# A change to a kernel

A Trainium2 kernel in raw Bass. Each change is traced through the code before it is run; then its result is given, and at the end why.

## The inputs

From the reference program:

~~~python
D_MODEL = 1024
BATCH = 1
SEQ = 256
DEPTH = 2
HEAD_DIM = 64
RMS_EPS = 1e-6
A_WIDTH = D_MODEL // 2
A_HEADS = A_WIDTH // HEAD_DIM
DECAY_LORA = 64
AAA_LORA = 64
GATE_LORA = 128
GN_EPS = 64e-5
B_WIDTH = D_MODEL // 2
B_GROUPS = 4
B_GROUP_DIM = B_WIDTH // B_GROUPS
CHUNK = 128
LN_EPS = 1e-5
OFF_K = A_WIDTH
OFF_V = 2 * A_WIDTH
OFF_W = 3 * A_WIDTH
OFF_A = OFF_W + DECAY_LORA
OFF_G = OFF_A + AAA_LORA
A_COLS = OFF_G + GATE_LORA
IN_COLS = A_COLS + 2 * B_WIDTH
Q_HEADS = D_MODEL // HEAD_DIM
KV_HEADS = 4
Q_PER_KV = Q_HEADS // KV_HEADS
WINDOW = 128
ROPE_THETA = 10000.0
QKV_COLS = (Q_HEADS + 2 * KV_HEADS) * HEAD_DIM
D_FF = 2816
N_EVEN = (DEPTH + 1) // 2
N_ODD = DEPTH // 2
kernel_name = "hybrid_rwkv7_gmlp_swa_macaron"
~~~

The reference program's inputs, by name, type and shape:

~~~text
x: float32 [1, 256, 1024]
positions: int32 [1, 256]
ffn1_norm: float32 [2, 1024]
ffn1_w_gate: float32 [2, 1024, 2816]
ffn1_w_up: float32 [2, 1024, 2816]
ffn1_w_down: float32 [2, 2816, 1024]
mix_norm: float32 [2, 1024]
ffn2_norm: float32 [2, 1024]
ffn2_w_gate: float32 [2, 1024, 2816]
ffn2_w_up: float32 [2, 1024, 2816]
ffn2_w_down: float32 [2, 2816, 1024]
ab_w_in: float32 [1, 1024, 2816]
ab_mu_shift: float32 [1, 1792]
rwkv_w0: float32 [1, 512]
rwkv_w_decay_up: float32 [1, 64, 512]
rwkv_a0: float32 [1, 512]
rwkv_w_aaa_up: float32 [1, 64, 512]
rwkv_w_gate_up: float32 [1, 128, 512]
rwkv_k_k: float32 [1, 512]
rwkv_k_a: float32 [1, 512]
rwkv_r_k: float32 [1, 8, 64]
rwkv_gn_gain: float32 [1, 512]
rwkv_gn_bias: float32 [1, 512]
sg_ln_gain: float32 [1, 512]
sg_ln_bias: float32 [1, 512]
sg_w_spatial: float32 [1, 4, 128, 128]
sg_b_spatial: float32 [1, 4, 128]
ab_w_out: float32 [1, 1024, 1024]
attn_w_qkv: float32 [1, 1024, 1536]
attn_b_qkv: float32 [1, 1536]
attn_q_norm: float32 [1, 64]
attn_k_norm: float32 [1, 64]
attn_sinks: float32 [1, 16]
attn_w_o: float32 [1, 1024, 1024]
attn_b_o: float32 [1, 1024]
~~~

## The kernel

This version passes the check below. Parts that the changes do not touch are left out, as marked.

~~~python
from contextlib import ExitStack
import concourse.bass as bass
from concourse import mybir
F32 = mybir.dt.float32
F32R = mybir.dt.float32r
I32 = mybir.dt.int32
ALU = mybir.AluOpType
ACT = mybir.ActivationFunctionType
AX = mybir.AxisListType.X
P = 128
D = 1024
T = 256
KD = D // P
# ... lines 14 to 16 left out
HD = 64
AH = 8
AW = 512
CT = AW // P
# ... lines 21 to 24 left out
QH = 16
# ... lines 26 to 48 left out
def build(nc, xT, gu_w, down_w, w_in, w_out, w_qkv, w_o, params, consts, positions, w_lora, w_gate,
          w_spatialT, b_spatial, out):
    with ExitStack() as ctx:
# ... lines 52 to 56 left out
        def S(name):
            if name not in sems:
                sems[name] = ctx.enter_context(nc.semaphore(name))
            return sems[name]
# ... lines 61 to 71 left out
        eps = sb("eps", [P, 4])
# ... lines 73 to 76 left out
        def at(name, off, shape, dt=F32):
            n = 4
            for s in shape[1:]:
                n *= s
            assert off % 32 == 0 and off + n <= room - 64, (name, off, n, room)
            return nc.alloc_sbuf_tensor_at(name, shape, dt, offset=base + off)
        KB = 1024
        TEMP = 0
        FREE = 8 * KB
        HOFF = FREE + (room - 64 - 8 * KB - 16 * KB - 44 * KB) // 32 * 32
        AHI = HOFF + 16 * KB
        ALO = AHI + 22 * KB
# ... lines 89 to 97 left out
        lin = [ps(f"lin{i}") for i in range(4)]
        mix = [ps(f"mix{i}") for i in range(4)]
        banks = mix + lin
        def pc(name, j=0, n=1, rows=slice(0, P)):
            return par[rows, PCOLS[name][0] + j:PCOLS[name][0] + j + n]
        def cc(name):
            a, n = CCOLS[name]
            return con[:, a:a + n]
        ident = cc("ident")
# ... lines 107 to 142 left out
        ETs = at("ETs", AHI + 14 * KB, [P, 3, CT, CH])
        Fs = at("Fs", ALO, [P, 3, CT, CH])
        ysum = at("ysum", HOFF, [P, CT, T])
        ysq = at("ysq", HOFF + 4 * KB, [P, CT, T])
        yst = at("yst", HOFF + 8 * KB, [P, 2, T])
        qz = at("qz", FREE, [P, 12, T])
        cosT = at("cosT", FREE + 12 * KB, [P, T])
# ... lines 150 to 165 stand in the diff
            full = (n1 - n0) // 4
            if full >= 2:
                with eng.Fori(0, full) as i:
# ... lines 169 to 176 left out
        GAIN_AFTER = {1: "mix_norm0", 3: "ffn2_norm0", 5: "ffn1_norm1", 7: "mix_norm1", 9: "ffn2_norm1"}
        NORM_NO = {-1: 1, 1: 2, 3: 3, 5: 4, 7: 5, 9: 6}
        HBASE = {-1: 0, 1: 8, 3: 16, 5: 24, 7: 32, 9: 40}
        def steps_to(n):
            return 4 + FIRST[n]
# ... lines 182 to 184 left out
        def _(sp):
            sp.dma_start(x[:, :, :], xT).then_inc(S("x_loaded"), 16)
            sp.dma_start(par[:, :], params).then_inc(S("params_loaded"), 16)
            srcs = {"gu": gu_w, "down": down_w, "w_in": w_in, "w_out": w_out, "qkv": w_qkv, "w_o": w_o}
            for n, (name, steps, tiles, inst) in enumerate(LINEARS):
                g0, src = FIRST[n], srcs[name]
                off = inst * steps if name in ("gu", "down") else 0
                def load(j, q, i):
                    slot = (g0 + q) % 4
                    if n > 0 or q >= 4:
                        sp.wait_ge(S("lo_done"), 2 * (g0 + j - 4) + 2)
# ... lines 196 to 198 left out
                if n == 0:
                    for j in range(4):
                        load(j, j, 0)
                    sp.dma_start(con[:, :], consts).then_inc(S("consts_loaded"), 16)
                    rounds(sp, 4, steps, load)
                else:
                    rounds(sp, 0, steps, load)
                if name == "w_in":
                    sp.wait_ge(S("evacuated"), steps_to(2))
                    sp.dma_start(wsT[:, :, :], w_spatialT).then_inc(S("spatial_loaded"), 16)
# ... lines 209 to 216 stand in the diff
            sp.wait_ge(S("stored"), 16)
        @block.scalar
        def _(act):
            link_at = [0]
            def link(ins):
                link_at[0] += 1
                ins.then_inc(S("act_link"), 1)
                act.wait_ge(S("act_link"), link_at[0])
            def split_hi(n, j, q, i=0):
# ... lines 226 to 228 left out
                for s in range(2):
# ... lines 230 to 233 left out
                    nc.scalar.activation(w_hi[:, (2 * (g0 + q) + s) % 4, 0:tiles * P],
                                         raw[:, slot, s * tiles * P:(s + 1) * tiles * P],
                                         ACT.Copy).then_inc(S("hi_done"), 1)
            def silu(n, j, q):
                m = KF * LINEARS[n][3] + j
                act.wait_ge(S("evacuated"), steps_to(n) + j + 1)
                act.wait_ge(S("act_made"), m + 1)
                nc.scalar.activation(sil[:, q % 2, :], pre[:, q % 2, 0, :], ACT.Silu).then_inc(S("silu_done"), 1)
            def new_h(n, k):
                m = HBASE[n] + k
                nc.scalar.activation(h_hi[:, k, :], x[:, k, :], ACT.Copy,
                                     scale=pc(GAIN_AFTER.get(n, "ffn1_norm0"), k)).then_inc(S("h_hi_done"), 1)
                if m >= 2:
                    act.wait_ge(S("sq_added"), m - 1)
                nc.scalar.activation(sq[:, k % 2, :], x[:, k, :], ACT.Square).then_inc(S("sq_done"), 1)
            def norm_root(no):
# ... lines 250 to 252 left out
                nc.scalar.activation(root[:, :], mix[0][:, 0:T], ACT.Sqrt, scale=1.0 / D,
                                     bias=eps[:, 0:1]).then_inc(S("root_done"), 1)
            def late(n, j, q):
# ... lines 256 to 258 left out
                elif n in GAIN_AFTER:
                    act.wait_ge(S("evacuated"), steps_to(n) + j + 1)
                    for k in ((j,) if name == "down" else (2 * j, 2 * j + 1)):
                        new_h(n, k)
                elif name == "w_in" and j == 3:
                    act.wait_ge(S("evacuated"), steps_to(n) + 4)
                    nc.scalar.activation(zz[:, 18:22, 1:T + 1], zz[:, 18:22, 1:T + 1], ACT.Gelu).then_inc(S("s_gelu"), 1)
                    nc.scalar.activation(zz[:, 14:18, 1:T + 1], zz[:, 14:18, 1:T + 1], ACT.Gelu).then_inc(S("u_gelu"), 1)
                elif name == "w_in" and j == 6:
                    act.wait_ge(S("s_centred"), 1)
                    nc.scalar.activation(gt[:, :, :], zz[:, 18:22, 1:T + 1], ACT.Square).then_inc(S("s_squared"), 1)
                elif name == "w_in" and j == 10:
                    act.wait_ge(S("s_var"), 1)
                    nc.scalar.activation(g_rstd[:, :], mix[1][:, T:2 * T], ACT.Sqrt, scale=1.0 / AW,
                                         bias=eps[:, 1:2]).then_inc(S("s_root"), 1)
                elif name == "qkv":
                    act.wait_ge(S("evacuated"), steps_to(n) + j + 1)
# ... lines 276 to 281 stand in the diff
                    nc.scalar.activation(zz[:, 18 + f, 1:T + 1], zz[:, 18 + f, 1:T + 1], ACT.Identity,
                                         scale=pc("ln_gain", f), bias=pc("ln_bias", f)).then_inc(S("s_normed"), 1)
                act.wait_ge(S("mixed"), ZA)
                nc.scalar.activation(th[0:64, :], zs[0:64, 12, :], ACT.Tanh).then_inc(S("tanh_done"), 1)
                for c in range(CT):
                    nc.scalar.activation(kq[:, c, :], zs[:, 4 + c, :], ACT.Copy, scale=pc("k_k", c)
                                         ).then_inc(S("kq_made"), 1)
                act.wait_ge(S("kq_made"), CT)
                nc.scalar.activation(cs[:, :, :], kq[:, :, :], ACT.Square).then_inc(S("kq_squared"), 1)
                nc.scalar.activation(sgx[:, :], zs[:, 13, :], ACT.Sigmoid).then_inc(S("gate_in"), 1)
                act.wait_ge(S("decay_up"), 1)
                for c in range(CT):
                    nc.scalar.activation(sd[:, c, :], lin[c // 2][:, (c % 2) * T:(c % 2 + 1) * T], ACT.Sigmoid,
                                         bias=pc("w0", c)).then_inc(S("sd_made"), 1)
                act.wait_ge(S("iclr_up"), 1)
                for c in range(CT):
                    nc.scalar.activation(ic[:, c, :], lin[2 + c // 2][:, (c % 2) * T:(c % 2 + 1) * T], ACT.Sigmoid,
                                         bias=pc("a0", c)).then_inc(S("ic_made"), 1)
# ... lines 300 to 302 left out
                for c in range(CT):
                    nc.scalar.activation(BT[:, c, :], ic[:, c, :], ACT.Identity, scale=pc("k_a", c),
                                         bias=kfb[:, c:c + 1]).then_inc(S("kf_made"), 1)
                act.wait_ge(S("kk_sums"), 1)
                nc.scalar.activation(root[:, :], mix[0][:, 0:T], ACT.Sqrt).then_inc(S("kk_root"), 1)
                act.wait_ge(S("cs_made"), 1)
                nc.scalar.activation(ep[:, :, :], cs[:, :, :], ACT.Exp, scale=-KAPPA).then_inc(S("ep_made"), 1)
                act.wait_ge(S("csm_made"), 1)
                nc.scalar.activation(sd[:, :, :], sd[:, :, :], ACT.Exp, scale=-KAPPA).then_inc(S("pprev_made"), 1)
                nc.scalar.activation(cs[:, :, :], cs[:, :, :], ACT.Exp, scale=KAPPA).then_inc(S("en_made"), 1)
                ev = [0]
                def copy(dst, src, wait, value, done):
                    act.wait_ge(S(wait), value)
                    ev[0] += 1
                    nc.scalar.activation(dst, src, ACT.Copy).then_inc(S(done), 1)
# ... lines 318 to 337 left out
                nc.scalar.activation(ysq[:, :, :], Yc[:, :, :], ACT.Square).then_inc(S("y_squared"), 1)
                act.wait_ge(S("y_var"), 1)
                nc.scalar.activation(yst[:, 0, :], mix[0][:, 0:T], ACT.Sqrt, scale=1.0 / HD,
                                     bias=eps[:, 2:3]).then_inc(S("y_root"), 1)
                act.wait_ge(S("y_scaled"), 2)
                for c in range(CT):
                    nc.scalar.activation(Yc[:, c, :], Yc[:, c, :], ACT.Identity, scale=pc("gn_gain", c),
                                         bias=pc("gn_bias", c)).then_inc(S("y_normed"), 1)
                for c in range(2):
                    act.wait_ge(S("y_gated"), c + 1)
# ... lines 348 to 383 stand in the diff
                    if it >= 2:
                        act.wait_ge(S("pv"), it - 1)
                    src = lin[b][:, :].rearrange("p (h k q) -> p h k q", h=2, k=2)
                    nc.scalar.activation(pT[:, b, :, 0:n + 1, :], src[:, :, 0:n + 1, :], ACT.Copy
                                         ).then_inc(S("pT_made"), 1)
                def heads(it):
                    n, c, b = it // 8, it % 8, it % 2
                    act.wait_ge(S("pv"), it + 1)
                    nc.scalar.activation(y_hi[:, c, n * P:(n + 1) * P], lin[2 + b][:, 0:P], ACT.Copy
                                         ).then_inc(S("o_hi_done"), 1)
                exps(0)
                for it in range(16):
                    if it + 1 < 16:
                        exps(it + 1)
# ... lines 398 to 403 stand in the diff
            for k in range(KD):
                new_h(-1, k)
            act.wait_ge(S("setup"), 1)
            for n, (name, steps, tiles, inst) in enumerate(LINEARS):
# ... lines 408 to 414 left out
                    norm_root(NORM_NO[n - 1])
                if name == "gu":
                    def step(j, q, i):
# ... lines 418 to 423 stand in the diff
                        late(n, j - 2, j - 2)
                if name in ("w_in", "qkv"):
                    for j in range(2):
                        late(n, steps - 2 + j, steps - 2 + j)
                    for j in range(2):
                        split_hi(n + 1, j, j)
                    (rwkv_gmlp if name == "w_in" else attention)()
        @block.vector
        def _(dve):
            link_at = [0]
            def link(ins):
                link_at[0] += 1
                ins.then_inc(S("dve_link"), 1)
                dve.wait_ge(S("dve_link"), link_at[0])
# ... lines 438 to 449 left out
            def scale_gu(n, j, q):
# ... lines 451 to 453 left out
                nc.vector.tensor_tensor(pre[:, q % 2, :, :], bank(n, q)[:, :].rearrange("p (a t) -> p a t", a=2),
                                        rB[:, :].unsqueeze(1).to_broadcast([P, 2, T]), ALU.mult
                                        ).then_inc(S("evacuated"), 1)
# ... lines 457 to 462 left out
            def late(n, j, q):
# ... lines 464 to 468 left out
                if name == "down":
                    nc.vector.scalar_tensor_tensor(out=x[:, j, :], in0=src[:, 0:T], scalar=0.5, in1=x[:, j, :],
                                                   op0=ALU.mult, op1=ALU.add).then_inc(S("evacuated"), 1)
                    if n in GAIN_AFTER:
                        new_h_lo(n, j)
                elif name in ("w_out", "w_o"):
                    if name == "w_o" and j == 0:
                        dve.wait_ge(S("b_o_added"), KD)
                    nc.vector.tensor_tensor(x[:, 2 * j:2 * j + 2, :], src[:, :].rearrange("p (a t) -> p a t", a=2),
                                            x[:, 2 * j:2 * j + 2, :], ALU.add).then_inc(S("evacuated"), 1)
                    new_h_lo(n, 2 * j)
                    new_h_lo(n, 2 * j + 1)
                else:
                    if name == "w_in":
                        f = 14 + 2 * j if j < 4 else 2 * (j - 4)
                        dst = zz[:, f:f + 2, 1:T + 1]
                    else:
                        dst = qz[:, 2 * j:2 * j + 2, :]
                    nc.vector.tensor_tensor(dst, src[:, :].rearrange("p (a t) -> p a t", a=2),
                                            rB[:, :].unsqueeze(1).to_broadcast([P, 2, T]), ALU.mult
                                            ).then_inc(S("evacuated"), 1)
# ... lines 490 to 506 left out
            def norm_factor(no):
                dve.wait_ge(S("root_done"), no)
                nc.vector.reciprocal(rB[:, :], root[:, :]).then_inc(S("norm_ready"), 1)
                dve.wait_ge(S("norm_ready"), no)
            def rwkv_gmlp():
# ... lines 512 to 518 left out
                nc.vector.tensor_tensor(wsT[:, :, :], wsT[:, :, :], cc("causal").unsqueeze(1).to_broadcast([P, 4, P]),
                                        ALU.mult).then_inc(S("ws_masked"), 1)
# ... lines 521 to 546 left out
                nc.vector.reciprocal(rB[:, :], root[:, :]).then_inc(S("kk_inv"), 1)
# ... lines 548 to 568 left out
                nc.vector.tensor_tensor(KT[:, :, :], zs[:, 4:8, :], cs[:, :, :], ALU.mult).then_inc(S("K_made"), 1)
                link(nc.vector.tensor_tensor(ic[:, :, :], ic[:, :, :], cs[:, :, :], ALU.mult))
                nc.vector.scalar_tensor_tensor(out=BT[:, :, :], in0=kq[:, :, :], scalar=-1.0, in1=ic[:, :, :],
                                               op0=ALU.mult, op1=ALU.mult).then_inc(S("B_made"), 1)
# ... lines 573 to 578 left out
                for m in range(2):
                    for half in range(2):
# ... lines 581 to 596 left out
                        for r, b in enumerate((mix[3], lin[2], mix[0])):
                            dve.wait_ge(S("z_t"), 5 * u4 + r + 1)
                            nc.vector.tensor_tensor(Zt[:, :, :], v3(b), Zt[:, :, :], ALU.add).then_inc(S("Z_made"), 1)
                            dve.wait_ge(S("Z_made"), 5 * u4 + r + 1)
                        for r, (bx, bz) in enumerate(((mix[2], mix[3]), (lin[1], lin[2]))):
# ... lines 602 to 604 left out
                            nc.vector.tensor_tensor(Zt[:, :, :], v3(bz), Zt[:, :, :], ALU.add).then_inc(S("Z_made"), 1)
                            dve.wait_ge(S("Z_made"), 5 * u4 + 4 + r)
                        dve.wait_ge(S("q_t"), u4 + 1)
                        nc.vector.tensor_tensor(AR[:, cs2, m, 1, :], mix[1][:, 0:2 * P].rearrange("p (c t) -> p c t", c=2),
                                                AR[:, cs2, m, 1, :], ALU.add).then_inc(S("Q_made"), 1)
                        for c2 in range(2):
# ... lines 611 to 614 left out
                            for u in range(4):
                                po, c = 64 * (u % 2), 2 * half + u // 2
                                nc.vector.tensor_tensor(
                                    ETs[po:po + 64, n, c, :], (mix[3], lin[0])[c2][po:po + 64, (u // 2) * CH:(u // 2 + 1) * CH],
                                    ident[po:po + 64, po:po + 64], ALU.add).then_inc(S("E_made"), 1)
# ... lines 620 to 650 left out
                nc.vector.reciprocal(yst[:, 1, :], yst[:, 0, :]).then_inc(S("y_inv"), 1)
                for c in range(2):
                    dve.wait_ge(S("y_spread"), c + 1)
                    nc.vector.tensor_tensor(Yc[:, 2 * c:2 * c + 2, :],
                                            lin[2 + c][:, :].rearrange("p (a t) -> p a t", a=2),
                                            Yc[:, 2 * c:2 * c + 2, :], ALU.mult).then_inc(S("y_scaled"), 1)
                dve.wait_ge(S("y_normed"), CT)
                link(nc.vector.tensor_tensor(Yc[:, :, :], Yc[:, :, :], bonus[:, :, :], ALU.add))
                for c in range(2):
                    dve.wait_ge(S("gate_up"), c + 1)
                    nc.vector.tensor_tensor(Yc[:, 2 * c:2 * c + 2, :],
                                            mix[1 + c][:, :].rearrange("p (a t) -> p a t", a=2),
                                            Yc[:, 2 * c:2 * c + 2, :], ALU.mult).then_inc(S("y_gated"), 1)
                for c in range(2):
                    dve.wait_ge(S("y_hi_done"), c + 1)
# ... lines 666 to 672 stand in the diff
                PI = 3.14159274101257
                dve.wait_ge(S("pos_loaded"), 16)
                link(nc.vector.tensor_copy(posf[:, :], posi[:, :]))
                link(nc.vector.tensor_scalar(posf[:, :], posf[:, :], pc("inv_freq"), None, ALU.mult))
                turns = posi[:, :].bitcast(F32)
                for dst, quarter in ((sinT, 0.0), (cosT, 0.25)):
                    link(nc.vector.tensor_scalar(turns, posf[:, :], 1.0 / 6.283185307179586, quarter, ALU.mult, ALU.add))
                    link(nc.vector.tensor_scalar(turns, turns, ROUND, -ROUND, ALU.add, ALU.add))
                    link(nc.vector.scalar_tensor_tensor(out=dst[:, :], in0=turns, scalar=-C1, in1=posf[:, :],
                                                        op0=ALU.mult, op1=ALU.add))
                    link(nc.vector.scalar_tensor_tensor(out=dst[:, :], in0=turns, scalar=-C2, in1=dst[:, :],
                                                        op0=ALU.mult, op1=ALU.add))
                    link(nc.vector.scalar_tensor_tensor(out=dst[:, :], in0=turns, scalar=-C3, in1=dst[:, :],
                                                        op0=ALU.mult, op1=ALU.add))
                    if quarter:
                        link(nc.vector.tensor_scalar(dst[:, :], dst[:, :], PI / 2, None, ALU.add))
# ... lines 689 to 741 stand in the diff
                    dve.wait_ge(S("o_hi_done"), it + 1)
                    nc.vector.tensor_tensor(y_lo[:, c, n * P:(n + 1) * P], lin[2 + b][:, 0:P],
# ... lines 744 to 752 stand in the diff
                heads_lo(14)
                heads_lo(15)
            for i, e in enumerate((RMS_EPS, LN_EPS, GN_EPS, 0.0)):
                nc.vector.memset(eps[:, i:i + 1], e).then_inc(S("setup_parts"), 1)
            nc.vector.memset(ones[:, :], 1.0).then_inc(S("setup"), 1)
            nc.vector.memset(root[:, :], 1.0).then_inc(S("evacuated"), 4)
# ... lines 759 to 762 left out
            for n, (name, steps, tiles, inst) in enumerate(LINEARS):
# ... lines 764 to 770 left out
                    norm_factor(NORM_NO[n - 1])
                if name == "gu":
                    def step(j, q, i):
# ... lines 774 to 783 stand in the diff
                    for j in range(2):
                        split_lo(n + 1, j, j)
                    (rwkv_gmlp if name == "w_in" else attention)()
# ... lines 787 to 789 left out
        def _(pool):
# ... lines 791 to 831 left out
            for n, (name, steps, tiles, inst) in enumerate(LINEARS):
# ... lines 833 to 837 left out
                elif name == "w_in":
                    pool.wait_ge(S("zz_zeroed"), 1)
                    for j in range(4, 11):
                        pool.wait_ge(S("evacuated"), steps_to(n) + j + 1)
# ... lines 842 to 846 left out
        def _(pe):
            mm = nc.tensor.matmul
# ... lines 849 to 859 left out
            def step(n, j, q, i=0):
                name, _, tiles, inst = LINEARS[n]
                g0 = FIRST[n]
                b = lin[(g0 + q) % 4]
                pe.wait_ge(S("evacuated"), g0 + j + 1)
                for s in range(2):
                    pe.wait_ge(S("lo_done"), 2 * (g0 + j) + s + 1)
                    sub = (2 * (g0 + q) + s) % 4
                    if name == "down":
                        ready = (lambda k: pe.wait_ge(S("a_ready"), KF * inst + k + 1)) if q == 0 else None
                        products(b[:, 0:T], sub, 0, tiles, a_hi, a_lo, s * tiles, s == 1, s == 0, ready)
                    elif name in ("w_out", "w_o"):
                        products(b[:, s * T:(s + 1) * T], sub, 0, tiles, y_hi, y_lo, 0, True, True, None)
                    else:
                        ready = (lambda k: pe.wait_ge(S("h_ready"), HBASE[n - 1] + k + 1)) if q == 0 and s == 0 else None
                        products(b[:, s * T:(s + 1) * T], sub, 0, tiles, h_hi, h_lo, 0, True, True, ready)
            def stats(no):
                pe.wait_ge(S("sq_added"), 8 * no)
                pe.wait_ge(S("setup"), 1)
                mm(mix[0][:, 0:T], ones[:, :], ssq[:, 0, :], start=True, stop=True).then_inc(S("stats_done"), 1)
# ... lines 880 to 890 left out
            def rwkv_gmlp():
                pe.wait_ge(S("consts_loaded"), 16)
                pe.wait_ge(S("evacuated"), steps_to(3))
# ... lines 894 to 1060 left out
                for c in range(CT):
                    ins = mm(mix[0][32 * c:32 * c + 32, 0:T], cc("pick"), ysq[:, c, :], start=True, stop=True)
                ins.then_inc(S("y_var"), 1)
                pe.wait_ge(S("y_inv"), 1)
                for c in range(2):
                    for a in range(2):
                        ins = mm(lin[2 + c][:, a * T:(a + 1) * T], cc("spread")[:, (2 * c + a) * P:(2 * c + a + 1) * P],
                                 yst[:, 1, :], start=True, stop=True)
# ... lines 1069 to 1123 stand in the diff
                    pe.wait_ge(S("pT_made"), it + 1)
                    if it >= 2:
                        pe.wait_ge(S("o_lo_done"), it - 1)
                    for p in range(2):
                        kv = 2 * (c // 4) + p
                        for k in range(n + 1):
                            ins = mm(lin[2 + b][64 * p:64 * p + 64, 0:P], v_tok[:, k, kv * HD:(kv + 1) * HD],
# ... lines 1131 to 1139 stand in the diff
                values(15)
                pe.wait_ge(S("o_lo_done"), 16)
            pe.wait_ge(S("setup"), 1)
            for n, (name, steps, tiles, inst) in enumerate(LINEARS):
                step(n, 0, 0)
                if n - 1 in NORM_NO:
                    stats(NORM_NO[n - 1])
                step(n, 1, 1)
                if name == "w_in":
                    for j in range(2, steps):
                        step(n, j, j)
                        during_w_in(j)
# ... lines 1152 to 1161 stand in the diff
    return AR[:, :, :, which, :]
def constants():
    import numpy as np
    c = np.zeros((P, NCON), np.float32)
    def put(name, a):
        c[:, CCOLS[name][0]:CCOLS[name][0] + CCOLS[name][1]] = a
    i, j = np.arange(P)[:, None], np.arange(P)[None, :]
    put("ident", i == j)
    put("head_ones", i // HD == j // HD)
    swap = np.zeros((P, P))
# ... lines 1172 to 1186 left out
    pick = np.zeros((P, 32))
# ... lines 1188 to 1190 left out
    spread = np.zeros((P, CT, P))
# ... lines 1192 to 1196 left out
def kernel(x, positions, ffn1_norm, ffn1_w_gate, ffn1_w_up, ffn1_w_down, mix_norm,
# ... lines 1198 to 1217 left out
    for wg, wu in ((ffn1_w_gate[0], ffn1_w_up[0]), (ffn2_w_gate[0], ffn2_w_up[0]),
                   (ffn1_w_gate[1], ffn1_w_up[1]), (ffn2_w_gate[1], ffn2_w_up[1])):
        g, u = tiles(wg, P), tiles(wu, P)
        gu.append(np.stack([g, u], 2).reshape(KF, P, 2 * KD * P))
    down = [tiles(w, P).reshape(KD, P, KF * P)
            for w in (ffn1_w_down[0], ffn2_w_down[0], ffn1_w_down[1], ffn2_w_down[1])]
    w_in = A(ab_w_in[0])
# ... lines 1225 to 1231 stand in the diff
    for layer in range(2):
        put(f"ffn1_norm{layer}", feature(ffn1_norm[layer]))
        put(f"mix_norm{layer}", feature(mix_norm[layer]))
        put(f"ffn2_norm{layer}", feature(ffn2_norm[layer]))
    for name, v in (("mu", ab_mu_shift), ("w0", rwkv_w0), ("a0", rwkv_a0), ("k_k", rwkv_k_k), ("k_a", rwkv_k_a),
                    ("r_k", rwkv_r_k), ("gn_gain", rwkv_gn_gain), ("gn_bias", rwkv_gn_bias), ("ln_gain", sg_ln_gain),
                    ("ln_bias", sg_ln_bias), ("b_o", attn_b_o)):
        put(name, feature(A(v)[0]))
    put("b_qkv", feature(A(attn_b_qkv)[0][qcols]))
    put("q_norm", np.tile(A(attn_q_norm)[0], 2)[:, None])
    put("k_norm", np.tile(A(attn_k_norm)[0], 2)[:, None])
# ... lines 1243 to 1262 left out
    args, ins = {}, {}
# ... lines 1264 to 1272 left out
~~~

## The check

Each version is built for the chip and then run in the instruction-level simulator with its race detector on. The run must end, and the outputs must be finite and agree with the reference within bounds. A version can fail by a data race, a semaphore race, a deadlock, NaN or inf, wrong values, a read of memory that it has not written, or a refusal by the build. The simulator fills memory that was never written with NaN and refuses most reads of bytes that still belong to an earlier tile.

## Change 1, to the kernel above

~~~diff
--- before.py
+++ after.py
@@ -150,16 +150,17 @@
         sinT = at("sinT", FREE + 13 * KB, [P, T])
         posf = at("posf", FREE + 14 * KB, [P, T])
         posi = at("posi", FREE + 15 * KB, [P, T], I32)
+        swap = at("swap", FREE + 16 * KB, [P, 2, P])
+        sm = at("sm", FREE + 17 * KB, [P, 8, 16])
+        rq = at("rq", FREE + 17 * KB + 512, [P, 2, QH])
+        trot = at("trot", FREE + 18 * KB, [P, 2, 2, T])
+        v_tok = at("v_tok", FREE + 22 * KB, [P, 2, T])
+        rk = at("rk", FREE + 24 * KB, [P, 2, T])
         qr = at("qr", AHI, [P, 10, T])
-        qsq = at("qsq", HOFF, [P, 10, T])
-        v_tok = at("v_tok", AHI + 10 * KB, [P, 2, T])
-        rq = at("rq", AHI + 12 * KB, [P, 2, QH])
-        rk = at("rk", AHI + 13 * KB, [P, 2, T])
-        trot = at("trot", ALO + 8 * KB, [P, 2, T])
-        sc = at("sc", ALO + 10 * KB, [P, 2, 2, T])
-        pT = at("pT", ALO + 14 * KB, [P, 2, 2, 2, P])
-        sm = at("sm", ALO + 18 * KB, [P, 16, 16])
-        att = at("att", TEMP, [P, 2, T])
+        qsq = at("qsq", ALO + 8 * KB, [P, 10, T])
+        NSC = 4
+        sc = at("sc", HOFF, [P, NSC, 2, T])
+        pT = at("pT", HOFF + 8 * KB, [P, 2, 2, 2, P])
         YSB = [(lin[0], lin[1]), (lin[2], lin[3]), (mix[0], mix[1])]
         block = ctx.enter_context(nc.Block())
         def rounds(eng, n0, n1, body):
@@ -209,8 +210,7 @@
                     sp.dma_start(bsp[:, :, :], b_spatial).then_inc(S("spatial_loaded"), 16)
                     sp.dma_start(lora[:, :], w_lora).then_inc(S("lora_loaded"), 16)
                     sp.dma_start(wgate[:, :], w_gate).then_inc(S("lora_loaded"), 16)
-                if name == "qkv":
-                    sp.wait_ge(S("evacuated"), steps_to(8))
+                if n == 6:
                     sp.dma_start(posi[:, :], positions).then_inc(S("pos_loaded"), 16)
             sp.wait_ge(S("evacuated"), steps_to(11) + LINEARS[11][1])
             sp.dma_start(out, x[:, :, :]).then_inc(S("stored"), 16)
@@ -276,6 +276,10 @@
                     for f in (2 * j, 2 * j + 1):
                         nc.scalar.activation(qz[:, f, :], qz[:, f, :], ACT.Identity,
                                              bias=pc("b_qkv", f)).then_inc(S("qkv_biased"), 1)
+                    if j != 1:
+                        act.wait_ge(S("qkv_biased"), 2 * j + 2)
+                        nc.scalar.activation(qsq[:, max(2 * j - 2, 0):max(2 * j - 2, 0) + 2, :], qz[:, 2 * j:2 * j + 2, :],
+                                             ACT.Square).then_inc(S("q_squared"), 1)
             def rwkv_gmlp():
                 act.wait_ge(S("s_scaled"), 1)
                 for f in range(4):
@@ -348,36 +352,21 @@
                     nc.scalar.activation(y_hi[:, 2 * c:2 * c + 2, :], Yc[:, 2 * c:2 * c + 2, :], ACT.Copy
                                          ).then_inc(S("y_hi_done"), 1)
             def attention():
-                act.wait_ge(S("angles"), 1)
-                nc.scalar.activation(sinT[:, :], sinT[:, :], ACT.Sin).then_inc(S("rope_tables"), 1)
-                nc.scalar.activation(cosT[:, :], cosT[:, :], ACT.Sin).then_inc(S("rope_tables"), 1)
-                act.wait_ge(S("qkv_biased"), 12)
-                nc.scalar.activation(qsq[:, :, :], qz[:, 0:10, :], ACT.Square).then_inc(S("q_squared"), 1)
-                act.wait_ge(S("q_squared"), 1)
-                for f in range(10):
-                    nc.scalar.activation(qz[:, f, :], qz[:, f, :], ACT.Copy,
-                                         scale=pc("q_norm" if f < 8 else "k_norm")).then_inc(S("q_gained"), 1)
                 act.wait_ge(S("q_sums"), 2)
+                nc.scalar.activation(rk[0:64, 0, :], mix[0][0:64, T:2 * T], ACT.Sqrt, scale=1.0 / HD,
+                                     bias=eps[0:64, 0:1]).then_inc(S("rk_root"), 1)
                 nc.scalar.activation(rq[:, :, :], mix[0][:, 0:2 * QH].rearrange("p (m h) -> p m h", m=2), ACT.Sqrt,
                                      scale=1.0 / HD, bias=eps[:, 0:1]).then_inc(S("rq_root"), 1)
-                nc.scalar.activation(rk[0:64, 0, :], mix[1][0:64, 0:T], ACT.Sqrt, scale=1.0 / HD,
-                                     bias=eps[0:64, 0:1]).then_inc(S("rk_root"), 1)
-                act.wait_ge(S("v_t"), 1)
-                nc.scalar.activation(v_tok[:, :, :], mix[3][:, :].rearrange("p (m f) -> p m f", m=2), ACT.Copy
-                                     ).then_inc(S("v_tok_made"), 1)
-                for f in range(KD):
-                    nc.scalar.activation(x[:, f, :], x[:, f, :], ACT.Identity, bias=pc("b_o", f)
-                                         ).then_inc(S("b_o_added"), 1)
                 def exps(it):
-                    n, c, b = it // 8, it % 8, it % 2
+                    n, c, b, sb_ = it // 8, it % 8, it % 2, it % NSC
                     W = P * (n + 1)
                     act.wait_ge(S("max_made"), it + 1)
                     for p in range(2):
-                        nc.scalar.activation(sc[:, b, p, 0:W], sc[:, b, p, 0:W], ACT.Exp,
-                                             bias=sm[:, 2, 2 * b + p:2 * b + p + 1],
-                                             accum_out=sm[:, 3, 2 * b + p:2 * b + p + 1]).then_inc(S("exp_made"), 1)
-                        nc.scalar.activation(sm[:, 4, 2 * b + p:2 * b + p + 1], pc("sinks", 2 * c + p), ACT.Exp,
-                                             bias=sm[:, 2, 2 * b + p:2 * b + p + 1]).then_inc(S("exp_made"), 1)
+                        st = 2 * sb_ + p
+                        nc.scalar.activation(sc[:, sb_, p, 0:W], sc[:, sb_, p, 0:W], ACT.Exp, bias=sm[:, 2, st:st + 1],
+                                             accum_out=sm[:, 3, st:st + 1]).then_inc(S("exp_made"), 1)
+                    nc.scalar.activation(sm[:, 4, 2 * sb_:2 * sb_ + 2], sm[:, 7, 2 * sb_:2 * sb_ + 2], ACT.Exp
+                                         ).then_inc(S("exp_made"), 1)
                 def probs(it):
                     n, b = it // 8, it % 2
                     act.wait_ge(S("p_t"), it + 1)
@@ -398,6 +387,9 @@
                     probs(it)
                     if it >= 1:
                         heads(it - 1)
+                    if it < KD:
+                        nc.scalar.activation(x[:, it, :], x[:, it, :], ACT.Identity, bias=pc("b_o", it)
+                                             ).then_inc(S("b_o_added"), 1)
                 heads(15)
             act.wait_ge(S("x_loaded"), 16)
             act.wait_ge(S("params_loaded"), 16)
@@ -418,6 +410,10 @@
                         split_hi(n, j, q, i)
                         silu(n, j - 2, q - 2)
                     rounds(act, 2, steps, step)
+                    if n == 6:
+                        act.wait_ge(S("angles"), 1)
+                        nc.scalar.activation(sinT[:, :], sinT[:, :], ACT.Sin).then_inc(S("rope_tables"), 1)
+                        nc.scalar.activation(cosT[:, :], cosT[:, :], ACT.Sin).then_inc(S("rope_tables"), 1)
                 else:
                     for j in range(2, steps):
                         split_hi(n, j, j)
@@ -666,7 +662,7 @@
                     nc.vector.tensor_tensor(y_lo[:, 2 * c:2 * c + 2, :], Yc[:, 2 * c:2 * c + 2, :],
                                             y_hi[:, 2 * c:2 * c + 2, :].bitcast(F32), ALU.subtract
                                             ).then_inc(S("y_lo_done"), 1)
-            def attention():
+            def rope_angles():
                 C1, C2 = 6.28125, 0.0019350051879882812
                 C3 = 6.283185307179586 - C1 - C2
                 ROUND = 12582912.0
@@ -689,53 +685,69 @@
                     link(nc.vector.tensor_scalar(dst[:, :], dst[:, :], PI, -PI, ALU.min, ALU.max))
                 link(nc.vector.tensor_scalar(sm[:, 0, :], pc("sinks", 0, QH), -1.0, None, ALU.mult))
                 nc.vector.memset(sm[:, 5, :], 0.0).then_inc(S("angles"), 1)
+                for which, name in enumerate(("q_norm", "k_norm")):
+                    nc.vector.tensor_scalar(swap[:, which, :], cc("rope_swap"), pc(name), None, ALU.mult
+                                            ).then_inc(S("swap_made"), 1)
+            def rope(k):
+                j = (0, 2, 3, 4, 5)[k]
+                f = 2 * j
+                dst = qr[:, (8 if j == 0 else f - 4):(8 if j == 0 else f - 4) + 2, :]
+                dve.wait_ge(S("qkv_biased"), f + 2)
+                dve.wait_ge(S("rope_tables"), 2)
+                link(nc.vector.scalar_tensor_tensor(out=dst, in0=qz[:, f:f + 2, :], scalar=pc("k_norm" if j == 0 else "q_norm"),
+                                                    in1=cosT[:, :].unsqueeze(1).to_broadcast([P, 2, T]),
+                                                    op0=ALU.mult, op1=ALU.mult))
+                dve.wait_ge(S("rot_t"), k + 1)
+                nc.vector.tensor_tensor(trot[:, k % 2, :, :], mix[1 + k % 2][:, :].rearrange("p (a t) -> p a t", a=2),
+                                        sinT[:, :].unsqueeze(1).to_broadcast([P, 2, T]), ALU.mult
+                                        ).then_inc(S("rot_used"), 1)
+                dve.wait_ge(S("rot_used"), k + 1)
+                nc.vector.tensor_tensor(dst, dst, trot[:, k % 2, :, :], ALU.add).then_inc(S("roped"), 1)
+            def during_qkv(j):
+                if j == 2:
+                    dve.wait_ge(S("v_t"), 1)
+                    nc.vector.tensor_copy(v_tok[:, :, :], mix[3][:, :].rearrange("p (m f) -> p m f", m=2)
+                                          ).then_inc(S("v_tok_made"), 1)
+                if j >= 2:
+                    rope((0, 0, 0, 1, 2, 3)[j])
+            def attention():
+                rope(4)
+                dve.wait_ge(S("rk_root"), 1)
+                nc.vector.reciprocal(rk[0:64, 1, :], rk[0:64, 0, :]).then_inc(S("rk_made"), 1)
                 dve.wait_ge(S("rq_root"), 1)
                 link(nc.vector.reciprocal(rq[:, :, :], rq[:, :, :]))
                 link(nc.vector.tensor_scalar(rq[:, :, :], rq[:, :, :], HD ** -0.5, None, ALU.mult))
-                dve.wait_ge(S("rk_root"), 1)
-                nc.vector.reciprocal(rk[0:64, 1, :], rk[0:64, 0, :]).then_inc(S("rk_made"), 1)
                 dve.wait_ge(S("rk_spread"), 1)
-                dve.wait_ge(S("q_gained"), 10)
-                nc.vector.tensor_tensor(qz[:, 8:10, :], mix[2][:, :].rearrange("p (a t) -> p a t", a=2), qz[:, 8:10, :],
+                dve.wait_ge(S("roped"), 5)
+                nc.vector.tensor_tensor(qr[:, 8:10, :], mix[3][:, :].rearrange("p (a t) -> p a t", a=2), qr[:, 8:10, :],
                                         ALU.mult).then_inc(S("k_scaled"), 1)
-                dve.wait_ge(S("k_scaled"), 1)
-                dve.wait_ge(S("rope_tables"), 2)
-                for c in (4, 0, 1, 2, 3):
-                    two = slice(2 * c, 2 * c + 2)
-                    link(nc.vector.tensor_tensor(qr[:, two, :], qz[:, two, :],
-                                                 cosT[:, :].unsqueeze(1).to_broadcast([P, 2, T]), ALU.mult))
-                    k = (4, 0, 1, 2, 3).index(c)
-                    dve.wait_ge(S("rot_t"), k + 1)
-                    nc.vector.tensor_tensor(trot[:, :, :], (lin[0], lin[1])[k % 2][:, :].rearrange("p (a t) -> p a t", a=2),
-                                            sinT[:, :].unsqueeze(1).to_broadcast([P, 2, T]), ALU.mult
-                                            ).then_inc(S("rot_used"), 1)
-                    dve.wait_ge(S("rot_used"), k + 1)
-                    nc.vector.tensor_tensor(qr[:, two, :], qr[:, two, :], trot[:, :, :], ALU.add
-                                            ).then_inc(S("roped"), 1)
-                    dve.wait_ge(S("roped"), k + 1)
                 def scores(it):
-                    n, c, b = it // 8, it % 8, it % 2
+                    n, c, b, sb_ = it // 8, it % 8, it % 2, it % NSC
                     W = P * (n + 1)
                     mask = cc("window")[:, 2 * P - W:2 * P]
                     dve.wait_ge(S("scores_t"), it + 1)
-                    if it >= 2:
-                        dve.wait_ge(S("p_t"), it - 1)
+                    if it >= NSC:
+                        dve.wait_ge(S("p_t"), it - NSC + 1)
                     for p in range(2):
-                        link(nc.vector.scalar_tensor_tensor(out=sc[:, b, p, 0:W], in0=mix[2 * b + p][:, 0:W],
-                                                            scalar=rq[:, n, 2 * c + p:2 * c + p + 1], in1=mask,
-                                                            op0=ALU.mult, op1=ALU.add))
-                    link(nc.vector.tensor_reduce(sm[:, 1, 2 * b:2 * b + 2], sc[:, b, :, 0:W], AX, ALU.max, negate=True))
-                    nc.vector.tensor_tensor(sm[:, 2, 2 * b:2 * b + 2], sm[:, 1, 2 * b:2 * b + 2],
-                                            sm[:, 0, 2 * c:2 * c + 2], ALU.min).then_inc(S("max_made"), 1)
+                        i = nc.vector.scalar_tensor_tensor(out=sc[:, sb_, p, 0:W], in0=mix[2 * b + p][:, 0:W],
+                                                           scalar=rq[:, n, 2 * c + p:2 * c + p + 1], in1=mask,
+                                                           op0=ALU.mult, op1=ALU.add)
+                        i.then_inc(S("masked"), 1)
+                    dve.wait_ge(S("masked"), 2 * it + 2)
+                    st = slice(2 * sb_, 2 * sb_ + 2)
+                    link(nc.vector.tensor_reduce(sm[:, 1, st], sc[:, sb_, :, 0:W], AX, ALU.max, negate=True))
+                    link(nc.vector.tensor_tensor(sm[:, 2, st], sm[:, 1, st], sm[:, 0, 2 * c:2 * c + 2], ALU.min))
+                    nc.vector.tensor_tensor(sm[:, 7, st], sm[:, 2, st], pc("sinks", 2 * c, 2), ALU.add
+                                            ).then_inc(S("max_made"), 1)
                 def normalise(it):
-                    n, c, b = it // 8, it % 8, it % 2
+                    n, c, b, sb_ = it // 8, it % 8, it % 2, it % NSC
                     W = P * (n + 1)
-                    dve.wait_ge(S("exp_made"), 4 * it + 4)
-                    link(nc.vector.tensor_tensor(sm[:, 5, 2 * b:2 * b + 2], sm[:, 3, 2 * b:2 * b + 2],
-                                                 sm[:, 4, 2 * b:2 * b + 2], ALU.add))
-                    link(nc.vector.reciprocal(sm[:, 6, 2 * b:2 * b + 2], sm[:, 5, 2 * b:2 * b + 2]))
+                    st = slice(2 * sb_, 2 * sb_ + 2)
+                    dve.wait_ge(S("exp_made"), 3 * it + 3)
+                    link(nc.vector.tensor_tensor(sm[:, 5, st], sm[:, 3, st], sm[:, 4, st], ALU.add))
+                    link(nc.vector.reciprocal(sm[:, 6, st], sm[:, 5, st]))
                     for p in range(2):
-                        nc.vector.tensor_scalar(sc[:, b, p, 0:W], sc[:, b, p, 0:W], sm[:, 6, 2 * b + p:2 * b + p + 1],
+                        nc.vector.tensor_scalar(sc[:, sb_, p, 0:W], sc[:, sb_, p, 0:W], sm[:, 6, 2 * sb_ + p:2 * sb_ + p + 1],
                                                 None, ALU.mult).then_inc(S("p_made"), 1)
                 def heads_lo(it):
                     n, c, b = it // 8, it % 8, it % 2
@@ -744,9 +756,10 @@
                                             y_hi[:, c, n * P:(n + 1) * P].bitcast(F32), ALU.subtract
                                             ).then_inc(S("o_lo_done"), 1)
                 scores(0)
+                scores(1)
                 for it in range(16):
-                    if it + 1 < 16:
-                        scores(it + 1)
+                    if it + 2 < 16:
+                        scores(it + 2)
                     normalise(it)
                     if it >= 2:
                         heads_lo(it - 2)
@@ -774,10 +787,14 @@
                         split_lo(n, j, q, i)
                         scale_gu(n, j - 2, q - 2)
                     rounds(dve, 2, steps, step)
+                    if n == 6:
+                        rope_angles()
                 else:
                     for j in range(2, steps):
                         split_lo(n, j, j)
                         late(n, j - 2, j - 2)
+                        if name == "qkv":
+                            during_qkv(j)
                 if name in ("w_in", "qkv"):
                     for j in range(2):
                         late(n, steps - 2 + j, steps - 2 + j)
@@ -1069,55 +1086,68 @@
                     ins.then_inc(S("y_spread"), 1)
                 pe.wait_ge(S("y_lo_done"), 2)
                 pe.wait_ge(S("u_used"), 1)
+            def rot(k):
+                f = 2 * (0, 2, 3, 4, 5)[k]
+                pe.wait_ge(S("swap_made"), 2)
+                pe.wait_ge(S("qkv_biased"), f + 2)
+                if k >= 2:
+                    pe.wait_ge(S("rot_used"), k - 1)
+                mm(mix[1 + k % 2][:, :], swap[:, 1 if k == 0 else 0, :], qz[:, f:f + 2, :], start=True, stop=True
+                   ).then_inc(S("rot_t"), 1)
+            def q_sums(c):
+                for m in range(2):
+                    ins = mm(mix[0][:, m * QH + 2 * c:m * QH + 2 * c + 2], qsq[:, 2 + c, m * P:(m + 1) * P],
+                             cc("pick")[:, 0:2], start=True, stop=True)
+                return ins
+            def during_qkv(j):
+                if j == 3:
+                    pe.wait_ge(S("qkv_biased"), 4)
+                    for m in range(2):
+                        for c in range(2):
+                            ins = nc.tensor.transpose(mix[3][:, (2 * m + c) * P:(2 * m + c + 1) * P],
+                                                      qz[:, 2 + c, m * P:(m + 1) * P], ident)
+                    ins.then_inc(S("v_t"), 1)
+                    rot(0)
+                if j == 5:
+                    rot(1)
             def attention():
-                pe.wait_ge(S("q_squared"), 1)
                 pe.wait_ge(S("norm_ready"), 5)
-                for m in range(2):
-                    for c in range(8):
-                        ins = mm(mix[0][:, m * QH + 2 * c:m * QH + 2 * c + 2], qsq[:, c, m * P:(m + 1) * P],
-                                 cc("pick")[:, 0:2], start=True, stop=True)
+                rot(2)
+                rot(3)
+                rot(4)
+                pe.wait_ge(S("q_squared"), 5)
+                for c in range(2):
+                    ins = mm(mix[0][32 * c:32 * c + 32, T:2 * T], cc("pick"), qsq[:, c, :], start=True, stop=True)
                 ins.then_inc(S("q_sums"), 1)
+                for c in range(8):
+                    ins = q_sums(c)
+                ins.then_inc(S("q_sums"), 1)
+                pe.wait_ge(S("rk_made"), 1)
+                pe.wait_ge(S("v_tok_made"), 1)
                 for c in range(2):
-                    ins = mm(mix[1][32 * c:32 * c + 32, 0:T], cc("pick"), qsq[:, 8 + c, :], start=True, stop=True)
-                ins.then_inc(S("q_sums"), 1)
-                for m in range(2):
-                    for c in range(2):
-                        ins = nc.tensor.transpose(mix[3][:, (2 * m + c) * P:(2 * m + c + 1) * P],
-                                                  qz[:, 10 + c, m * P:(m + 1) * P], ident)
-                ins.then_inc(S("v_t"), 1)
-                pe.wait_ge(S("rk_made"), 1)
-                for c in range(2):
-                    ins = mm(mix[2][:, c * T:(c + 1) * T], cc("spread")[0:64, c * P:(c + 1) * P], rk[0:64, 1, :],
+                    ins = mm(mix[3][:, c * T:(c + 1) * T], cc("spread")[0:64, c * P:(c + 1) * P], rk[0:64, 1, :],
                              start=True, stop=True)
                 ins.then_inc(S("rk_spread"), 1)
                 pe.wait_ge(S("k_scaled"), 1)
-                pe.wait_ge(S("q_gained"), 10)
                 pe.wait_ge(S("evacuated"), steps_to(9))
-                for k, c in enumerate((4, 0, 1, 2, 3)):
-                    if k >= 2:
-                        pe.wait_ge(S("rot_used"), k - 1)
-                    mm(lin[k % 2][:, :], cc("rope_swap"), qz[:, 2 * c:2 * c + 2, :], start=True, stop=True
-                       ).then_inc(S("rot_t"), 1)
-                pe.wait_ge(S("roped"), 5)
-                pe.wait_ge(S("v_tok_made"), 1)
                 def scores(it):
                     n, c, b = it // 8, it % 8, it % 2
                     if it >= 2:
-                        pe.wait_ge(S("max_made"), it - 1)
+                        pe.wait_ge(S("masked"), 2 * it - 2)
                     for p in range(2):
                         r = slice(64 * p, 64 * p + 64)
                         ins = mm(mix[2 * b + p][:, 0:P * (n + 1)], qr[r, c, n * P:(n + 1) * P],
                                  qr[r, 8 + c // 4, 0:P * (n + 1)], start=True, stop=True)
                     ins.then_inc(S("scores_t"), 1)
                 def transposes(it):
-                    n, b = it // 8, it % 2
+                    n, b, sb_ = it // 8, it % 2, it % NSC
                     pe.wait_ge(S("p_made"), 2 * it + 2)
                     if it >= 2:
                         pe.wait_ge(S("pT_made"), it - 1)
                     for p in range(2):
                         for k in range(n + 1):
                             ins = nc.tensor.transpose(lin[b][:, (2 * p + k) * P:(2 * p + k + 1) * P],
-                                                      sc[:, b, p, k * P:(k + 1) * P], ident)
+                                                      sc[:, sb_, p, k * P:(k + 1) * P], ident)
                     ins.then_inc(S("p_t"), 1)
                 def values(it):
                     n, c, b = it // 8, it % 8, it % 2
@@ -1131,9 +1161,10 @@
                                      pT[:, b, p, k, :], start=k == 0, stop=k == n)
                     ins.then_inc(S("pv"), 1)
                 scores(0)
+                scores(1)
                 for it in range(16):
-                    if it + 1 < 16:
-                        scores(it + 1)
+                    if it + 2 < 16:
+                        scores(it + 2)
                     transposes(it)
                     if it >= 1:
                         values(it - 1)
@@ -1152,10 +1183,13 @@
                     rwkv_gmlp()
                 elif name == "down":
                     rounds(pe, 2, steps, lambda j, q, i: step(n, j, q, i))
+                elif name == "qkv":
+                    for j in range(2, steps):
+                        step(n, j, j)
+                        during_qkv(j)
+                    attention()
                 else:
                     rounds(pe, 2, steps, lambda j, q, i: step(n, j, q, i))
-                    if name == "qkv":
-                        attention()
 def v3(bank):
     return bank[:, :].rearrange("p (u t) -> p u t", u=4)
 def tok4(AR, which):
@@ -1225,7 +1259,7 @@
     w_in = np.concatenate([w_in[:, ZA * P:], w_in[:, :ZA * P]], 1)
     order = [h for half in range(2) for i in range(4) for h in (8 * half + i, 8 * half + 4 + i)]
     cols = np.concatenate([np.arange(h * HD, (h + 1) * HD) for h in order])
-    qcols = np.concatenate([cols, np.arange(QH * HD, 12 * P)])
+    qcols = np.concatenate([np.arange(QH * HD, 12 * P), cols])
     par = np.zeros((P, NPAR), np.float32)
     def put(name, a):
         par[:, PCOLS[name][0]:PCOLS[name][0] + PCOLS[name][1]] = a
~~~

### Trace

1. Hunks in order.
- Layout: `swap`, `sm`, `rq`, `trot`, `v_tok`, `rk` go to FREE+16 KB to FREE+26 KB; `qsq` to ALO+8 KB; `sc` (4 slots) to HOFF and `pT` to HOFF+8 KB; `att` is removed.
- SP: `posi` is loaded at the end of n=6; the wait `evacuated >= steps_to(8)` is gone.
- ACT `late` for qkv: a Square per step j != 1, incrementing `q_squared`.
- ACT `attention`: Sin, gains and the v copy are removed; the `rk` root reads mix[0]; `exps` makes 3 increments per trip; `b_o` moves into the trip loop.
- ACT n=6: Sin on `sinT` and `cosT`.
- DVE: `attention` is split into `rope_angles` (n=6), `rope`, `during_qkv` and a shorter `attention`; scores run two ahead, with `masked` new.
- DVE main loop: `rope_angles()` for n=6, `during_qkv(j)` after `late(n, j - 2, j - 2)`.
- PE: `rot`, `q_sums`, `during_qkv`, a shorter `attention`, a qkv branch in the main loop.
- Host: `qcols` puts K and V tiles before Q.

2. Host order against indices. `qcols` now gives 2 K tiles (f=0,1), 2 V tiles (f=2,3) and 8 Q tiles (f=4 to 11). `rope` uses j=(0,2,3,4,5)[k], with j=0 to `qr[:, 8:10]` and the others to f-4, so Q lands in 0 to 7. The v transposes read `qz[:, 2 + c]`. `b_qkv` uses the same `qcols`. The indices agree; the weight-column line is left out.

3. Layout sizes. `swap` is 1 KB (16 to 17), `sm` 8*16*4 = 512 B, `rq` 128 B at 17.5 KB, `trot` 4 KB (18 to 22), `v_tok` 2 KB (22 to 24), `rk` 2 KB (24 to 26). None overlap one another or `posi` at 15 to 16 KB. `sc` is 4*2*256*4 = 8 KB and `pT` 4 KB, meeting at HOFF+8 KB. `qsq` is 10 KB, ALO+8 to ALO+18. The `sm` rows used are 0 to 7, within 8.

4. Position load and tables. Does moving `posi` to n=6 create a cycle? SP issues the DMA after its n=6 loads, whose last wait is on `lo_done` for a step four back. DVE reaches `rope_angles()` after its `rounds`, so those splits have been issued. DVE then waits `pos_loaded`, and ACT waits `angles` after its own rounds. Nothing in `rope_angles` waits on ACT's Sin. No cycle here. `swap_made` gets 2 increments and PE waits for 2.

5. The qkv stage on DVE. Six steps of two tiles follow from 12 qz tiles. The loop is `for j in range(2, steps)`: `split_lo(n, j, j)`, `late(n, j - 2, j - 2)`, `during_qkv(j)`. Hence the DVE order is:
- j=2: split 2, late 0, `during_qkv(2)`, which waits `v_t` 1, copies `v_tok`, and does rope(0).
- j=3: split 3, late 1, rope(1).
- j=4: split 4, late 2, rope(2).
- j=5: split 5, late 3, rope(3).
- tail: late 4, late 5; then `attention` does rope(4).

6. Question: can the `v_t` wait at j=2 be met? PE makes `v_t` in `during_qkv(3)`, after `step(n, 3, 3)` and after `pe.wait_ge(S("qkv_biased"), 4)`. ACT produces `qkv_biased` two per step, each step behind `act.wait_ge(S("evacuated"), steps_to(n) + j + 1)`. The value 4 needs ACT's late 1, so it needs `evacuated` at steps_to(8)+2.

7. Who raises `evacuated` that far? The initial memset adds 4 and each step's DVE evacuation adds 1; PE's own wait `evacuated >= g0 + j + 1` for reuse of one of 4 banks agrees with that count. steps_to(8) = 4 + FIRST[8] is the count before any qkv step, so steps_to(8)+2 needs DVE's late(8, 1). That call stands at DVE j=3, behind `during_qkv(2)`. The cycle is DVE at `v_t`, then PE at `qkv_biased` 4, then ACT at `evacuated` steps_to(8)+2, then DVE late 1, which sits behind the blocked wait.

8. A second edge of the same stall: PE's `step(n, 3, 3)` waits `lo_done >= 2 * (g0 + 3) + 1`, and DVE calls `split_lo(n, 3, 3)` only at j=3. The body of `split_lo` is left out, so this edge is supporting; step 7 stands on printed lines.

9. Could some earlier increment have left `v_t` at 1 already? Parts of the recurrent stage are left out, so the name alone does not exclude it. The remaining waits settle it. rope(0) at j=2 waits `rot_t` 1, and `rot(0)` is also issued by PE only in `during_qkv(3)`, behind `qkv_biased` 4. rope(1) at j=3 has f=4 and waits `qkv_biased` 6, which needs ACT's late 2 and `evacuated` steps_to(8)+3, while DVE's late 2 comes at j=4. That wait cannot be met either, with no reference to `v_t`.

10. Do later trips share the fault? rope(2) at j=4 has f=6 and waits `qkv_biased` 8, needing late 3 at j=5. rope(3) at j=5 has f=8 and waits 10, needing late 4 in the tail. The rope calls run one step ahead of their evacuation throughout. Only rope(4), after the tail, is placed behind its inputs.

11. Does queue behaviour free DVE? The Trainium skill's PSUM page states that the VectorE queue is strict FIFO, so late 1 cannot pass a blocked wait in front of it. Other engines add no evacuation of qkv: the instruction adding to `evacuated` in that stage is the `nc.vector.tensor_tensor` in DVE `late`.

12. Remaining places, briefly. `q_squared` gets five increments (j = 0, 2, 3, 4, 5) and PE waits 5. `exp_made` gets 3 per trip against `3 * it + 3`. `masked` gets 2 per trip; PE at it=2 waits 2, which frees the two mix banks of trip 0. `sc` slot reuse at it=4 waits `p_t` 1, the transposes of trip 0. At it=15 the waits are `p_t` 12 and `masked` 28, both consistent. `q_sums` reaches 2 and ACT waits 2. A rot matmul writes 2*256 = 512 fp32 columns, exactly one bank.

13. Weighing. The cycle in steps 6, 7 and 9 depends on no timing: the first block is DVE at j=2 of qkv, waiting for values that need its own late 1. The tables and layout give no earlier certain fault on the printed lines. The forecast is a deadlock in the qkv projection, with DVE, ACT and PE waiting on one another.

Verdict before the run: it deadlocks (chance of passing: 3 in 100).

### Result

The version deadlocked.

~~~text
DeadlockException: Deadlock detected!
simulate(): machine quiescent with 43 timeline(s) still parked — deadlock:
  core 0 I-1635: parked on SemWait { wait: SyncWait { sync_type: semaphore, id: 108, ant_name: Some("evacuated"), wait_mode: sem_ge_imm, wait_value: Some(111), wait_reg: None }, receive_overhead_ns: 8 }
  core 0 I-3046: parked on SemWait { wait: SyncWait { sync_type: semaphore, id: 228, ant_name: Some("v_t"), wait_mode: sem_ge_imm, wait_value: Some(1), wait_reg: None }, receive_overhead_ns: 7 }
  core 0 I-4052: parked on SemWait { wait: SyncWait { sync_type: semaphore, id: 114, ant_name: Some("sq_done"), wait_mode: sem_ge_imm, wait_value: Some(41), wait_reg: None }, receive_overhead_ns: 8 }
  core 0 I-622: parked on SemWait { wait: SyncWait { sync_type: semaphore, id: 107, ant_name: Some("lo_done"), wait_mode: sem_ge_imm, wait_value: Some(218), wait_reg: None }, receive_overhead_ns: 0 }
  core 0 I-8609: parked on SemWait { wait: SyncWait { sync_type: semaphore, id: 107, ant_name: Some("lo_done"), wait_mode: sem_ge_imm, wait_value: Some(217), wait_reg: None }, receive_overhead_ns: 29 }
[cut]
~~~

## Trying a fix

Steps 6 to 10 found it: DVE's `v_t` 1 and ACT's `evacuated` 111 (109 + 2) are step 7's cycle; PE's `lo_done` 217 (2 * 108 + 1) is step 8's edge. The fault is DVE's early copy and ropes; moving them behind their producers keeps the overlap.

~~~diff
--- before.py
+++ after.py
@@ -705,12 +705,13 @@
                 nc.vector.tensor_tensor(dst, dst, trot[:, k % 2, :, :], ALU.add).then_inc(S("roped"), 1)
             def during_qkv(j):
-                if j == 2:
+                if j == 3:
                     dve.wait_ge(S("v_t"), 1)
                     nc.vector.tensor_copy(v_tok[:, :, :], mix[3][:, :].rearrange("p (m f) -> p m f", m=2)
                                           ).then_inc(S("v_tok_made"), 1)
-                if j >= 2:
-                    rope((0, 0, 0, 1, 2, 3)[j])
+                if j in (3, 5):
+                    rope(j // 4)
             def attention():
-                rope(4)
+                for k in (2, 3, 4):
+                    rope(k)
                 dve.wait_ge(S("rk_root"), 1)
                 nc.vector.reciprocal(rk[0:64, 1, :], rk[0:64, 0, :]).then_inc(S("rk_made"), 1)
~~~

At j=3 DVE has issued split 3 and late 1, so PE reaches `v_t` and `rot(0)`; at j=5 split 5 and late 2 precede rope(1). Ropes 2 to 4 follow the tail and `rot_used` frees their banks in order. All five `roped` increments remain. The remaining risk is a fault in the attention stage, which the first run never reached, or a layout overlap with left-out tensors; the printed counts agree, so passing is likely. Chance of passing: 85 in 100.

The patched version passed the check.

The run confirms that the moved waits can be met; it was not tried on a chip. Two phrases need correcting. "step 7's cycle": PE never reached `qkv_biased` 4, so the loop that closed is DVE and PE through step 8's edge. "keeps the overlap": ropes 2 and 3 leave the loop; at j=4 and j=5, where change 1 called them, PE's `rot(2)` and `rot(3)` could not yet serve them. The patch cures the fault; no single hunk is proven alone.

## Why change 1 failed

Rule, from the code: an engine's in-order stream must not wait for something that needs its own later instruction; the Trainium skill's PSUM page calls the VectorE queue strict FIFO. Before the change DVE's ropes and ACT's copy of V stood in `attention`, behind every split and evacuation of the projection. The wait cycle is in the program, so a chip would hang as well (not run).

The trace in hindsight. Step 8 holds the deciding edge, though it calls it only "supporting": it says that PE's step 3 needs split 3, and the run shows PE parked at that wait. That `split_lo` raises `lo_done` stands in its left-out body.

Step 7, "then PE at `qkv_biased` 4": PE never gets there, because it is parked earlier, in step 3. The needs that the step lists are real: split 3 alone would not have freed DVE, since late 1 stands behind the same wait.

Step 10, "one step ahead of their evacuation throughout": rope(0) waits for `qkv_biased` 2, which needs late 0, already issued at j=2; what it lacks is `rot(0)`. Ropes 1 to 3 are one step ahead of their evacuations, and ropes 2 and 3 also need `rot(2)` and `rot(3)`, which PE issues in `attention`.

The patched version calls rope(1) at j=5, after late 2, and ropes 2 and 3 after the tail. The result settles the doubt in step 9: `v_t` was still below 1.

To carry over. When work is slipped into a software-pipelined loop on one engine, check for each new wait that its producer needs, directly or through other engines, nothing that the same engine issues after that wait, be it in the same trip, in a later trip or after the loop.
